# Deferred post-mixer normalisation: residual stream held scaled by the mixer RMS through the FFN norm, then restored on GpSimd

A Trainium2 kernel in raw Bass, reviewed for correctness before it was run.

## The reference

~~~python
import jax, jax.numpy as jnp
from jax import lax
import numpy as np
D_MODEL = 2048
BATCH = 1
SEQ = 256
DEPTH = 1
DEC_BATCH = 8
DEC_SEQ = 1
PAST_LEN = 2048
PAGE_SIZE = 128
HEAD_DIM = 64
N_HEADS_A = 16
N_KV_A = 2
G_A = N_HEADS_A // N_KV_A
N_HEADS_B = 16
D_A = N_HEADS_A * HEAD_DIM
D_B = N_HEADS_B * HEAD_DIM
D_MIX = D_A + D_B
D_IN = D_A + 2 * N_KV_A * HEAD_DIM + 3 * D_B
WINDOW_A = 128
DILATIONS = ((128, 1), (512, 4), (2048, 16))
WINDOW_B_MAX = 2048
ROT_DIM = HEAD_DIM // 4
ROPE_THETA = 500000.0
D_FF = 5632
CONV_W = 3
BLOCK = 128
EPS = 1e-6
NEG = -1e30
kernel_name = 'hymba_swa_sink_dilated_convffn_step'
def _rms_norm(x, g):
    xf = x.astype(jnp.float32)
    y = xf * lax.rsqrt(jnp.mean(xf * xf, axis=-1, keepdims=True) + EPS)
    return (y * g.astype(jnp.float32)).astype(x.dtype)
def _rope(x, pos):
    half = ROT_DIM // 2
    inv = ROPE_THETA ** (-jnp.arange(half, dtype=jnp.float32) * (2.0 / ROT_DIM))
    ang = pos.astype(jnp.float32)[:, None] * inv[None, :]
    shape = (ang.shape[0],) + (1,) * (x.ndim - 3) + (half,)
    c = jnp.cos(ang).reshape(shape)
    s = jnp.sin(ang).reshape(shape)
    xr = x[..., :ROT_DIM].astype(jnp.float32)
    x1, x2 = xr[..., :half], xr[..., half:]
    rot = jnp.concatenate([x1 * c - x2 * s, x2 * c + x1 * s], axis=-1).astype(x.dtype)
    return jnp.concatenate([rot, x[..., ROT_DIM:]], axis=-1)
def _project(h, w_in, pos):
    N, L, _ = h.shape
    z = h @ w_in
    cuts = list(np.cumsum([D_A, N_KV_A * HEAD_DIM, N_KV_A * HEAD_DIM, D_B, D_B]))
    qa, ka, va, qb, kb, vb = jnp.split(z, cuts, axis=-1)
    qa = _rope(qa.reshape(N, L, N_KV_A, G_A, HEAD_DIM), pos)
    ka = _rope(ka.reshape(N, L, N_KV_A, HEAD_DIM), pos)
    va = va.reshape(N, L, N_KV_A, HEAD_DIM)
    qb = _rope(qb.reshape(N, L, N_HEADS_B, HEAD_DIM), pos)
    kb = _rope(kb.reshape(N, L, N_HEADS_B, HEAD_DIM), pos)
    vb = vb.reshape(N, L, N_HEADS_B, HEAD_DIM)
    return qa, ka, va, qb, kb, vb
def _banded(q, k, v, max_dist):
    N, L, Hk, G, Dh = q.shape
    nb = -(-L // BLOCK)
    Lp = nb * BLOCK
    pad = Lp - L
    qf = jnp.pad(q.astype(jnp.float32), ((0, 0), (0, pad), (0, 0), (0, 0), (0, 0)))
    kf = jnp.pad(k.astype(jnp.float32), ((0, 0), (0, pad), (0, 0), (0, 0)))
    vf = jnp.pad(v.astype(jnp.float32), ((0, 0), (0, pad), (0, 0), (0, 0)))
    qb = qf.reshape(N, nb, BLOCK, Hk, G, Dh)
    kb = kf.reshape(N, nb, BLOCK, Hk, Dh)
    vb = vf.reshape(N, nb, BLOCK, Hk, Dh)
    kk = jnp.concatenate([jnp.pad(kb, ((0, 0), (1, 0), (0, 0), (0, 0), (0, 0)))[:, :-1], kb], axis=2)
    vv = jnp.concatenate([jnp.pad(vb, ((0, 0), (1, 0), (0, 0), (0, 0), (0, 0)))[:, :-1], vb], axis=2)
    s = jnp.einsum('nbqhgd,nbkhd->nbhgqk', qb, kk) * (HEAD_DIM ** -0.5)
    blk = jnp.arange(nb)[:, None, None]
    qi = jnp.arange(BLOCK)[None, :, None]
    kj = jnp.arange(2 * BLOCK)[None, None, :]
    dist = BLOCK + qi - kj
    kpos = (blk - 1) * BLOCK + kj
    valid = (dist >= 0) & (dist <= max_dist) & (kpos >= 0)
    s = jnp.where(valid[None, :, None, None], s, NEG)
    m = jnp.max(s, axis=-1)
    p = jnp.exp(s - m[..., None])
    l = jnp.sum(p, axis=-1)
    num = jnp.einsum('nbhgqk,nbkhd->nbqhgd', p, vv).reshape(N, Lp, Hk, G, Dh)[:, :L]
    m = m.transpose(0, 1, 4, 2, 3).reshape(N, Lp, Hk, G)[:, :L]
    l = l.transpose(0, 1, 4, 2, 3).reshape(N, Lp, Hk, G)[:, :L]
    return num, m, l
def _local_sample(q, k_all, v_all, qpos, kpos, max_dist):
    s = jnp.einsum('nqhgd,nkhd->nhgqk', q.astype(jnp.float32), k_all.astype(jnp.float32)) * (HEAD_DIM ** -0.5)
    dist = qpos[:, None] - kpos[None, :]
    valid = (dist >= 0) & (dist <= max_dist)
    s = jnp.where(valid, s, NEG)
    m = jnp.max(s, axis=-1)
    p = jnp.exp(s - m[..., None])
    l = jnp.sum(p, axis=-1)
    num = jnp.einsum('nhgqk,nkhd->nqhgd', p, v_all.astype(jnp.float32))
    return num, m.transpose(0, 3, 1, 2), l.transpose(0, 3, 1, 2)
def _sink_normalise(num, m, l, sink):
    sink = sink.astype(jnp.float32)
    m2 = jnp.maximum(m, sink)
    a = jnp.exp(m - m2)
    den = l * a + jnp.exp(sink - m2)
    return num * (a / den)[..., None]
def _dilated_prompt(q, k, v, window, dil):
    N, L, H, Dh = q.shape
    Ld = L // dil
    def fold(t):
        return t.reshape(N, Ld, dil, H, Dh).transpose(0, 2, 1, 3, 4).reshape(N * dil, Ld, H, Dh)
    num, m, l = _banded(fold(q)[:, :, :, None], fold(k), fold(v), window // dil)
    num = num[:, :, :, 0].reshape(N, dil, Ld, H, Dh).transpose(0, 2, 1, 3, 4).reshape(N, L, H, Dh)
    m = m[..., 0].reshape(N, dil, Ld, H).transpose(0, 2, 1, 3).reshape(N, L, H)
    l = l[..., 0].reshape(N, dil, Ld, H).transpose(0, 2, 1, 3).reshape(N, L, H)
    return num, m, l
def _dilated_sample(q, k_all, v_all, n_buf, window, dil):
    S = q.shape[1]
    nj = window // dil + 1
    idx = n_buf + jnp.arange(S)[:, None] - dil * jnp.arange(nj)[None, :]
    valid = idx >= 0
    idx = jnp.maximum(idx, 0)
    kg = k_all[:, idx].astype(jnp.float32)
    vg = v_all[:, idx].astype(jnp.float32)
    s = jnp.einsum('nqhd,nqjhd->nqhj', q.astype(jnp.float32), kg) * (HEAD_DIM ** -0.5)
    s = jnp.where(valid[None, :, None, :], s, NEG)
    m = jnp.max(s, axis=-1)
    p = jnp.exp(s - m[..., None])
    l = jnp.sum(p, axis=-1)
    num = jnp.einsum('nqhj,nqjhd->nqhd', p, vg)
    return num, m, l
def _merge_dilations(parts):
    m_star = jnp.max(jnp.stack([p[1] for p in parts]), axis=0)
    num = sum(jnp.exp(p[1] - m_star)[..., None] * p[0] for p in parts)
    den = sum(jnp.exp(p[1] - m_star) * p[2] for p in parts)
    return num / den[..., None]
def _mixer_and_ffn(x, o_a, o_b, prev_conv, w_out, g_out_a, g_out_b, g_post_mix, g_pre_ffn, g_post_ffn,
                   w_gate, w_up, conv_w, conv_b, w_down):
    N, L, _ = x.shape
    dt = x.dtype
    o = jnp.concatenate([_rms_norm(o_a.reshape(N, L, D_A).astype(dt), g_out_a),
                         _rms_norm(o_b.reshape(N, L, D_B).astype(dt), g_out_b)], axis=-1)
    x = x + _rms_norm(o @ w_out, g_post_mix).astype(dt)
    h = _rms_norm(x, g_pre_ffn)
    u = h @ w_gate
    up = h @ w_up
    u_pad = jnp.concatenate([prev_conv.astype(u.dtype), u], axis=1)
    c = conv_b + sum(conv_w[j] * u_pad[:, j:j + L] for j in range(CONV_W))
    y = (jax.nn.gelu(c, approximate=True) * up) @ w_down
    x = x + _rms_norm(y, g_post_ffn).astype(dt)
    return x, u_pad[:, L:]
def _layer_prompt(x, w_in, w_out, attn_sinks, g_out_a, g_out_b, g_pre_mix, g_post_mix, g_pre_ffn, g_post_ffn,
                  w_gate, w_up, conv_w, conv_b, w_down):
    N, L, _ = x.shape
    pos = jnp.arange(L, dtype=jnp.int32)
    h = _rms_norm(x, g_pre_mix)
    qa, ka, va, qb, kb, vb = _project(h, w_in, pos)
    num, m, l = _banded(qa, ka, va, WINDOW_A)
    o_a = _sink_normalise(num, m, l, attn_sinks)
    o_b = _merge_dilations([_dilated_prompt(qb, kb, vb, w, d) for w, d in DILATIONS])
    prev = jnp.zeros((N, CONV_W - 1, D_FF), x.dtype)
    x, conv_state = _mixer_and_ffn(x, o_a, o_b, prev, w_out, g_out_a, g_out_b, g_post_mix, g_pre_ffn,
                                   g_post_ffn, w_gate, w_up, conv_w, conv_b, w_down)
    na = min(WINDOW_A, L)
    nbf = min(WINDOW_B_MAX, L)
    return x, (ka[:, L - na:], va[:, L - na:], kb[:, L - nbf:], vb[:, L - nbf:], conv_state)
def _layer_sample(x, c_a_k, c_a_v, c_b_k, c_b_v, c_conv, w_in, w_out, attn_sinks, g_out_a, g_out_b,
                  g_pre_mix, g_post_mix, g_pre_ffn, g_post_ffn, w_gate, w_up, conv_w, conv_b, w_down):
    N, S, _ = x.shape
    pos = PAST_LEN + jnp.arange(S, dtype=jnp.int32)
    h = _rms_norm(x, g_pre_mix)
    qa, ka, va, qb, kb, vb = _project(h, w_in, pos)
    na = c_a_k.shape[1]
    ka_all = jnp.concatenate([c_a_k.astype(ka.dtype), ka], axis=1)
    va_all = jnp.concatenate([c_a_v.astype(va.dtype), va], axis=1)
    kpos = PAST_LEN - na + jnp.arange(na + S, dtype=jnp.int32)
    num, m, l = _local_sample(qa, ka_all, va_all, pos, kpos, WINDOW_A)
    o_a = _sink_normalise(num, m, l, attn_sinks)
    nbf = c_b_k.shape[1]
    kb_all = jnp.concatenate([c_b_k.astype(kb.dtype), kb], axis=1)
    vb_all = jnp.concatenate([c_b_v.astype(vb.dtype), vb], axis=1)
    o_b = _merge_dilations([_dilated_sample(qb, kb_all, vb_all, nbf, w, d) for w, d in DILATIONS])
    x, conv_state = _mixer_and_ffn(x, o_a, o_b, c_conv, w_out, g_out_a, g_out_b, g_post_mix, g_pre_ffn,
                                   g_post_ffn, w_gate, w_up, conv_w, conv_b, w_down)
    return x, (ka, va, kb, vb, conv_state)
def setup_inputs(seed: int = 0) -> dict:
    key = jax.random.key(seed)
    ks = jax.random.split(key, 24)
    def nrm(k, shape, scale):
        return jax.random.normal(k, shape, jnp.float32) * scale
    na = min(WINDOW_A, PAST_LEN)
    nbf = min(WINDOW_B_MAX, PAST_LEN)
    return {
        'x_prompt': nrm(ks[0], (BATCH, SEQ, D_MODEL), 1.0),
        'x_sample': nrm(ks[1], (DEC_BATCH, DEC_SEQ, D_MODEL), 1.0),
        'cache_a_k': nrm(ks[2], (DEPTH, DEC_BATCH, na, N_KV_A, HEAD_DIM), 1.0),
        'cache_a_v': nrm(ks[3], (DEPTH, DEC_BATCH, na, N_KV_A, HEAD_DIM), 1.0),
        'cache_b_k': nrm(ks[4], (DEPTH, DEC_BATCH, nbf, N_HEADS_B, HEAD_DIM), 1.0),
        'cache_b_v': nrm(ks[5], (DEPTH, DEC_BATCH, nbf, N_HEADS_B, HEAD_DIM), 1.0),
        'state_conv': nrm(ks[6], (DEPTH, DEC_BATCH, CONV_W - 1, D_FF), 1.0),
        'w_in': nrm(ks[7], (DEPTH, D_MODEL, D_IN), D_MODEL ** -0.5),
        'w_out': nrm(ks[8], (DEPTH, D_MIX, D_MODEL), D_MIX ** -0.5),
        'attn_sinks': nrm(ks[9], (DEPTH, N_KV_A, G_A), 0.5),
        'g_out_a': 1.0 + nrm(ks[10], (DEPTH, D_A), 0.05),
        'g_out_b': 1.0 + nrm(ks[11], (DEPTH, D_B), 0.05),
        'g_pre_mix': 1.0 + nrm(ks[12], (DEPTH, D_MODEL), 0.05),
        'g_post_mix': 1.0 + nrm(ks[13], (DEPTH, D_MODEL), 0.05),
        'g_pre_ffn': 1.0 + nrm(ks[14], (DEPTH, D_MODEL), 0.05),
        'g_post_ffn': 1.0 + nrm(ks[15], (DEPTH, D_MODEL), 0.05),
        'w_gate': nrm(ks[16], (DEPTH, D_MODEL, D_FF), D_MODEL ** -0.5),
        'w_up': nrm(ks[17], (DEPTH, D_MODEL, D_FF), D_MODEL ** -0.5),
        'conv_w': nrm(ks[18], (DEPTH, CONV_W, D_FF), CONV_W ** -0.5),
        'conv_b': nrm(ks[19], (DEPTH, D_FF), 0.02),
        'w_down': nrm(ks[20], (DEPTH, D_FF, D_MODEL), D_FF ** -0.5),
    }
def reference(x_prompt, x_sample, cache_a_k, cache_a_v, cache_b_k, cache_b_v, state_conv, w_in, w_out,
              attn_sinks, g_out_a, g_out_b, g_pre_mix, g_post_mix, g_pre_ffn, g_post_ffn, w_gate, w_up,
              conv_w, conv_b, w_down):
    xp, xs = x_prompt, x_sample
    outs_p = [[] for _ in range(5)]
    outs_s = [[] for _ in range(5)]
    for i in range(DEPTH):
        lw = (w_in[i], w_out[i], attn_sinks[i], g_out_a[i], g_out_b[i], g_pre_mix[i], g_post_mix[i],
              g_pre_ffn[i], g_post_ffn[i], w_gate[i], w_up[i], conv_w[i], conv_b[i], w_down[i])
        xp, st_p = _layer_prompt(xp, *lw)
        xs, st_s = _layer_sample(xs, cache_a_k[i], cache_a_v[i], cache_b_k[i], cache_b_v[i], state_conv[i], *lw)
        for j in range(5):
            outs_p[j].append(st_p[j])
            outs_s[j].append(st_s[j])
    sp = [jnp.stack(o, axis=0) for o in outs_p]
    ss = [jnp.stack(o, axis=0) for o in outs_s]
    return (xp, xs, sp[0], sp[1], sp[2], sp[3], sp[4], ss[0], ss[1], ss[2], ss[3], ss[4])
_drawn_inputs = setup_inputs
def setup_inputs(seed=0):
    import zlib
    import numpy as np
    out = dict(_drawn_inputs(seed))
    spreads = {}
    factors = {'attn_sinks': 4.401, 'conv_b': 4.979}
    for name, (base, spread) in spreads.items():
        noise = np.random.default_rng([zlib.crc32(name.encode()), seed]).standard_normal(out[name].shape)
        drawn = base * np.exp(spread * noise) if base else spread * noise
        out[name] = __import__('jax').numpy.asarray(drawn.astype(out[name].dtype))
    for name, factor in factors.items():
        out[name] = (out[name] * factor).astype(out[name].dtype)
    return out
~~~

## The kernel before

This version passed the check below.

Parts that the change does not touch are left out, as marked.

~~~python
from contextlib import ExitStack
import numpy as np
import concourse.bass as bass
from concourse import mybir
F32 = mybir.dt.float32
F32R = mybir.dt.float32r
ALU = mybir.AluOpType
ACT = mybir.ActivationFunctionType
AX = mybir.AxisListType
P = 128
D_MODEL, D_FF = 2048, 5632
HD, H_A, KV_A, H_B = 64, 16, 2, 16
SEQ, NDEC, PAST = 256, 8, 2048
TOK = SEQ + NDEC
ROW = 320
GROW = 288
STEP = 8
ROT, THETA, EPS = 16, 500000.0, 1e-6
SCALE = HD ** -0.5
WINDOW_A = 128
DILATIONS = ((128, 1), (512, 4), (2048, 16))
NEG = 1e30
MT = D_MODEL // P
OT = 8
FT = D_FF // P
CH = 1024
RING = 4
G_IN = 17
G_OUT = D_MODEL // 256
G_FF = D_FF // 256
N_IN, N_OUTA, N_OUTB, N_GU, N_DOWN = G_IN * 4, G_OUT * 2, G_OUT * 2, G_FF * 8, 2 * FT
CHUNKS = N_IN + N_OUTA + N_OUTB + N_GU + N_DOWN
SUMS = MT // 2 - 1
OUT_V = 6
QT = TOK // 4
ADD_PE = ((2, 7), (3, 0), (4, 1), (5, 2), (6, 7), (7, 0))
ADD_DVE = (0, 4, 5)
STORES = ((0, 1, 1), (1, 2, 2), (2, 4, 2), (12, 14, 1), (4, 6, 2), (8, 10, 2), (6, 8, 2), (14, 16, 1), (10, 11, 1), (11, 12, 2))
STEPS = N_IN + N_OUTA
N_ATT = STEPS
B_OUTB = STEPS
B_GU = B_OUTB + N_OUTB
B_DOWN = B_GU + N_GU
KEYS_B = 320
KB = KEYS_B + 1
KA = WINDOW_A + 1
PIECE = 4
PIECES = HD // PIECE
ON_DVE = 2
KSPLIT_A = ((0, 65), (65, KA))
C_GPM, C_GQM, C_GPF, C_GQF = 0, 16, 32, 48
C_GOUT = 64
C_SINK = 80
C_SROW = C_SINK + H_A
C_CW = C_SROW + 1
C_CB = C_CW + 3 * FT
C_ST = C_CB + FT
N_PAR = C_ST + FT * 16
T_COS, T_SIN, T_MA, T_MB, T_MD = 0, TOK, 2 * TOK, 2 * TOK + 384, 2 * TOK + 768
N_TAB = T_MD + KB
SWAP = list(range(8, 16)) + list(range(0, 8)) + list(range(16, 32))
# ... lines 62 to 66 left out
GROUPS = groups_in()
GI = {(kind, t): gi for gi, (kind, t, _) in enumerate(GROUPS)}
PAIRS = 16
FIRST = 8
WARM = 12
X_PARTS = ((0, 2), (2, 4), (4, 8), (8, 12), (12, 16))
# ... lines 73 to 78 left out
K_STEPS = (26, 28, 31, 33, 35, 37, 39, 41)
V_STEPS = (43, 46, 47, 50, 51, 54, 55, 58, 59, 62, 63, 66, 67, 70, 71, 72)
K_SLOT = (0, 1, 2, 0, 1, 2, 0, 1)
V_SLOT = (4, 5, 0, 1, 2, 3, 4, 5, 2, 3, 4, 5, 2, 3, 4, 5)
# ... lines 83 to 135 left out
PLAN = make_plan()
MISC = [s for n in sorted(PLAN) for s in PLAN[n]
# ... lines 138 to 140 left out
class Line:
    def __init__(self, eng, sem):
        self.eng, self.sem, self.n, self.at = eng, sem, 0, 0
    def do(self, ins):
        ins.then_inc(self.sem, 1)
        self.n += 1
        return self.n
    def need(self, n):
        self.eng.wait_ge(self.sem, self.at + n)
    def step(self, ins):
        self.need(self.do(ins))
    def loop(self, i, per):
        self.at, self.start, self.per = i * per, self.n, per
    def end(self, trips):
        assert self.n - self.start == self.per
        self.at = 0
        self.n = self.start + trips * self.per
def build(nc, d):
    ctx = ExitStack()
    with ctx:
        def sem(name):
            return ctx.enter_context(nc.semaphore(name))
        def sb(name, shape, dt=F32, into=ctx):
            return into.enter_context(nc.sbuf_tensor(name, shape, dt))
# ... lines 165 to 180 left out
        with ExitStack() as att:
# ... lines 182 to 203 left out
            QK = sa("QK", [P, P])
# ... lines 205 to 214 left out
            PT = sa("PT", [P, 2, 384])
# ... lines 216 to 219 left out
            with ExitStack() as a2:
                xsq = sb("xsq", [P, MT, TOK], F32, a2)
            with ExitStack() as a2:
                KtA = sb("KtA", [P, NDEC, KA], F32, a2)
                VtA = sb("VtA", [65, 2, NDEC, P], F32, a2)
                aP = sb("aP", [P, KA], F32, a2)
                aPT = sb("aPT", [65, 256], F32, a2)
            with ExitStack() as a2:
                K2 = sb("K2", [P, NDEC, KEYS_B], F32, a2)
                sb("align_k", [P, 912], F32, a2)
                K1 = sb("K1", [P, NDEC, KEYS_B], F32, a2)
            Kt = (K0, K1, K2)
            Vt = [k[:, PIECE * c:PIECE * c + PIECE] for k in Kt for c in range(2)]
        NU = SEQ + 2 + 3 * NDEC
        with ExitStack() as ffn:
            with ExitStack() as over:
                sqx = sb("sqx", [P, MT, TOK], F32, over)
            sb("align_g", [P, 16], F32, ffn)
            gg = sb("gg", [P, FT * 2 * GROW + 2 * STEP], F32R, ffn)
            steps = gg[:, 0:2 * (2 * GROW + STEP)].rearrange("p (k c) -> p k c", k=2)
            level = gg[:, 2 * STEP:].rearrange("p (k c) -> p k c", k=FT)
            U = sb("U", [P, 2, NU], F32, ffn)
            cv = sb("cv", [P, 2, NU - 2], F32, ffn)
            ge = sb("ge", [P, 2, TOK], F32, ffn)
            up = sb("up", [P, 2, TOK], F32, ffn)
            cp = sb("cp", [P, FT, 2], F32, ffn)
            sq, sqa = ge, up
# ... lines 247 to 262 left out
        ps = ctx.enter_context(nc.psum_tensor("ps", [P, 8, 512], F32))
        B_S, B_T, B_M = 4, 6, 7
# ... lines 265 to 298 left out
        v_row, v_prod, v_sum = sem("v_row"), sem("v_prod"), sem("v_sum")
        self_arg, self_exp, o_rows = sem("self_arg"), sem("self_exp"), sem("o_rows")
        norm_a = sem("norm_a")
        squares_ready = sem("squares_ready")
        o_normed, oh_ready, o1_ready, o2_ready = sem("o_normed"), sem("oh_ready"), sem("o1_ready"), sem("o2_ready")
        aq_ready = sem("aq_ready")
        a_min, a_exp, a_p, aV_done = sem("a_min"), sem("a_exp"), sem("a_p"), sem("aV_done")
        b_exp = sem("b_exp")
        ysq_ready, ysq_used = sem("ysq_ready"), sem("ysq_used")
        x1_ready, h2h_ready, h2l_ready = sem("x1_ready"), sem("h2h_ready"), sem("h2l_ready")
        sum_ready = sem("sum_ready")
        rB_ready = sem("rB_ready")
        state_ready, u_ready, tap_ready, conv_ready = (sem(n) for n in ("state_ready", "u_ready", "tap_ready", "conv_ready"))
        u_kept = sem("u_kept")
        gelu_ready, up_taken, g_ready, gh_ready, gl_ready = (
            sem(n) for n in ("gelu_ready", "up_taken", "g_ready", "gh_ready", "gl_ready"))
        down_done = sem("down_done")
        down_v = sem("down_v")
        out_ready = [sem(f"out_ready{c}") for c in range(MT // 2)]
        ysq2_ready = sem("ysq2_ready")
        quarters_ready, part_ready, rP_ready = sem("quarters_ready"), sem("part_ready"), sem("rP_ready")
        yg_ready, sqx_ready = sem("yg_ready"), sem("sqx_ready")
        rS_ready, zr_ready, pe_out = (sem(n) for n in ("rS_ready", "zr_ready", "pe_out"))
        y_tile, y_last, ysum_ready, ypart_ready = (sem(n) for n in ("y_tile", "y_last", "ysum_ready", "ypart_ready"))
# ... lines 323 to 330 left out
        def _(sp):
# ... lines 332 to 336 left out
            def load_x(c):
                k0, k1 = X_PARTS[c]
                sp.dma_start(xT[:, k0:k1], d["x"][:, k0:k1]).then_inc(x_landed[c], 16)
            def load_in(n):
                g, c = part_in(n)
# ... lines 342 to 377 left out
            for j0, j1, n in STORES:
                sp.wait_ge(out_ready[j0 // 2], n)
                sp.dma_start(d["out_y"][:, j0:j1], yT[:, j0:j1]).then_inc(stored, 16)
            sp.wait_ge(stored, 16 * len(STORES))
        @block.scalar
        def _(act):
            line = Line(act, act_line)
            def split(c):
                n, slot, lap = c
                act.wait_ge(raw_landed[slot], lap * 16 + 16)
                if not isinstance(n, int) or n >= RING:
                    act.wait_ge(weights_used, n - (RING - 1))
                nc.scalar.copy(wh[:, slot], raw[:, slot]).then_inc(hi_ready, 1)
            def free_misc(ins):
                ins.then_inc(misc_free, 1)
            def stage(kind, *a):
# ... lines 394 to 401 left out
                elif kind == "vtr":
                    T, = a
# ... lines 404 to 406 left out
                    if T == 4:
                        nc.scalar.copy(vnA[:], ps[:, B_M, 0:256].rearrange("p (b c) -> p b c", b=2)).then_inc(misc_free, 1)
                    else:
                        nc.scalar.copy(vn[:, T % 2], ps[:, B_M].rearrange("p (b c) -> p b c", b=2)).then_inc(misc_free, 1)
                elif kind == "vdec":
                    act.wait_ge(misc_ready, misc(kind) + 1)
                    nc.scalar.copy(vdec[:], ps[0:NDEC, B_M, 0:P]).then_inc(misc_free, 1)
                elif kind == "S":
                    p, = a
                    for h in range(2):
# ... lines 417 to 421 left out
                        nc.scalar.activation(Sm[:, hd % 4, P:384], Sm[:, hd % 4, P:384], ACT.Exp, scale=-1.0,
                                             bias=m[:, 1:2], accum_out=ll[:, p % 2, h, 1:2]).then_inc(exp_ready, 1)
                    if p < 8:
                        act.wait_ge(sinkarg_ready, p + 1)
                        nc.scalar.activation(es[:, p % 2], es[:, p % 2], ACT.Exp).then_inc(sinkexp_ready, 1)
                elif kind == "T":
                    p, h = a
                    act.wait_ge(pt_ready, 2 * p + h + 1)
                    if p:
                        act.wait_ge(pv_ready, p)
                    nc.scalar.copy(PT[:, h], ps[:, B_T, 0:384]).then_inc(pt_copied, 1)
                elif kind == "O":
                    p, = a
# ... lines 435 to 442 left out
                elif kind == "aR":
                    act.wait_ge(misc_ready, misc(kind, *a) + 1)
                    line.do(nc.scalar.copy(aPT[0:65, 0:128], ps[0:65, B_M, 0:128]))
                    nc.scalar.copy(aPT[0:64, 128:256], ps[0:64, B_M, 128:256]).then_inc(misc_free, 1)
                elif kind == "aV":
                    act.wait_ge(misc_ready, misc(kind, *a) + 1)
                    nc.scalar.copy(oR[:], ps[:, B_M, 0:256]).then_inc(misc_free, 1)
                elif kind == "bP":
                    act.wait_ge(misc_free, misc("bS", OT - 1) + 1)
                    nc.scalar.activation(bP[:], bP[:], ACT.Exp, scale=-1.0, bias=bmn, accum_out=bl).then_inc(b_exp, 1)
                elif kind == "va":
                    i, = a
# ... lines 455 to 486 left out
                elif kind == "N":
                    X, q = a
                    act.wait_ge(misc_ready, misc(kind, *a) + 1)
                    c = SEQ if (X, q) == (1, 0) else TOK
                    nc.scalar.copy(part[:, q, 0:c], ps[:, B_M, 0:c]).then_inc(misc_free, 1)
                elif kind == "NF":
                    X, = a
                    act.wait_ge(misc_ready, misc(kind, *a) + 1)
                    nc.scalar.activation(rms[:], ps[:, B_M, 0:TOK], ACT.Sqrt, bias=eps[:],
                                         scale=1.0 / (32 * OT * P)).then_inc(misc_free, 1)
                elif kind == "G":
                    X, j0, j1 = a
# ... lines 499 to 501 left out
                    for j in range(j0, j1):
                        act.wait_ge(o_normed, OT * X + j + 1)
                        dst = hh[:, j] if X else oBh[:, j]
                        nc.scalar.activation(dst, oT[X][:, j], ACT.Copy,
                                             scale=par[:, C_GOUT + 8 * X + j:C_GOUT + 8 * X + j + 1]).then_inc(oh_ready, 1)
            act.dma_start(par[:, 0:C_CW], d["par"][:, 0:C_CW]).then_inc(gains_landed, 16)
            act.wait_ge(const_ready, 1)
            line.do(nc.scalar.activation(small[:, 100:101], eps[:], ACT.Sqrt))
            act.wait_ge(gains_landed, 16)
            def high(c):
                act.wait_ge(x_landed[c], 16)
                for j in range(*X_PARTS[c]):
                    nc.scalar.activation(hh[:, j], xT[:, j], ACT.Copy,
                                         scale=par[:, C_GPM + j:C_GPM + j + 1]).then_inc(xh_ready, 1)
            def square_x(q):
                nc.scalar.activation(xsq[:, 4 * q:4 * q + 4], xT[:, 4 * q:4 * q + 4], ACT.Square).then_inc(xsq_act, 1)
            def split_half(n, half):
                cols = slice(CH // 2 * half, CH // 2 * (half + 1))
                act.wait_ge(raw_landed[n], 16)
                nc.scalar.copy(wh[:, n, cols], raw[:, n, cols]).then_inc(hi_ready if half else half_hi, 1)
            high(0)
            split_half(0, 0)
# ... lines 524 to 569 left out
            for m in range(2):
                act.wait_ge(y_last, m + 1)
                nc.scalar.activation(cv[:, m, 0:TOK], yT[:, MT - 2 + m], ACT.Square).then_inc(ysq_ready, 1)
                if m == 0:
                    act.wait_ge(ysum_ready, 1)
                    nc.scalar.activation(rms[:], ps[:, B_M, 0:TOK], ACT.Copy, scale=1.0 / 32).then_inc(ypart_ready, 1)
                    split(chunk(B_OUTB, G_OUT // 2 - 1, 4, 6))
            act.wait_ge(ysq_ready, G_OUT + 1)
            for j in (MT - 2, MT - 1):
                ins = nc.scalar.activation(yT[:, j], yT[:, j], ACT.Copy, scale=par[:, C_GQM + j:C_GQM + j + 1])
                if j == MT - 2:
                    line.do(ins)
                else:
                    ins.then_inc(yg_ready, 1)
            act.wait_ge(sum_ready, 1)
            nc.scalar.activation(rms[:], ps[:, B_M, 0:TOK], ACT.Sqrt, bias=eps[:], scale=1.0 / D_MODEL).then_inc(norm_a, 1)
            split(chunk(B_GU, 0, 8, 3))
            splits = ((), (4, 5), (6, 7), (8, 9))
            for q in range(MT // 4):
                for j in range(4 * q, 4 * q + 4):
                    act.wait_ge(x1_ready, j + 1 if j < 2 else j // 2 + 2)
                    nc.scalar.activation(hh[:, j], xT[:, j], ACT.Copy,
                                         scale=par[:, C_GPF + j:C_GPF + j + 1]).then_inc(h2h_ready, 1)
                for jj in (2 * q, 2 * q + 1):
                    nc.scalar.activation(sqx[:, 2 * jj:2 * jj + 2], xT[:, 2 * jj:2 * jj + 2],
                                         ACT.Square).then_inc(sqx_ready, 1)
                for c in splits[q]:
                    split(chunk(B_GU, 0, 8, c))
            split(chunk(B_GU, 0, 8, 10))
            act.wait_ge(sum_ready, 2)
            nc.scalar.copy(rms[:], ps[:, B_M, 0:TOK]).then_inc(norm_a, 1)
            split(chunk(B_GU, 0, 8, 11))
            act.wait_ge(sum_ready, 3)
            nc.scalar.activation(rms[:], ps[:, 6, 0:TOK], ACT.Sqrt, bias=eps[:],
                                 scale=1.0 / (32 * D_MODEL)).then_inc(norm_a, 1)
            def ffn_gate(i, at):
                for j in {0: (), 1: (6,)}.get(at, (3, 4, 5, 6)):
                    split(chunk(B_GU, i, 8, j))
                act.wait_ge(u_ready, i + 1)
                for k in range(2):
                    nc.scalar.activation(cv[:, k], U[:, k, 0:NU - 2], ACT.Identity,
                                         scale=par[:, bass.ds(i * 2 + (C_CW + k), 1)],
                                         bias=par[:, bass.ds(i * 2 + (C_CB + k), 1)]).then_inc(tap_ready, 1)
                split(chunk(B_GU, i, 8, 12 if at == 0 else 7))
                act.wait_ge(conv_ready, i + 1)
                line.do(nc.scalar.activation(ge[:, :, 0:SEQ], cv[:, :, 0:SEQ], ACT.Gelu_apprx_tanh))
                nc.scalar.activation(ge[:, :, SEQ:TOK], cv[:, :, SEQ + 2:NU - 2:3], ACT.Gelu_apprx_tanh).then_inc(gelu_ready, 1)
                for j in (13,) if at == 0 else (8, 9, 10):
                    split(chunk(B_GU, i, 8, j))
                act.wait_ge(g_ready, i + 1)
                nc.scalar.copy(hidden(0, i), up[:]).then_inc(gh_ready, 1)
            ffn_gate(0, 0)
            ffn_gate(1, 1)
            line.loop(0, 1)
            with act.Fori(0, G_FF - 2) as i:
                line.loop(i, 1)
                ffn_gate(i + 2, 2)
            line.end(G_FF - 2)
            line.step(nc.scalar.activation(sq[:, 0, 0:1], eps[:], ACT.Sqrt))
            for half in range(2):
                with act.Fori(0, FT // 4 - half) as i:
                    for j in range(4):
                        split(chunk(B_DOWN + FT * half, i, 4, j + 3))
                if half == 1:
                    split(chunk(B_DOWN + FT, FT // 4 - 1, 4, 3))
                for m in range(8):
# ... lines 636 to 640 left out
                    if half == 1 and m == 6:
                        act.wait_ge(quarters_ready, 1)
                        nc.scalar.activation(rms[:], ps[:, 4, 0:TOK], ACT.Copy, scale=1.0 / 32).then_inc(part_ready, 1)
            act.wait_ge(sum_ready, 4)
            nc.scalar.activation(rms[:, 0:QT], ps[:, 5, 0:QT], ACT.Sqrt, bias=eps[:], scale=1.0 / D_MODEL).then_inc(norm_a, 1)
            act.wait_ge(rP_ready, 2)
            nc.scalar.copy(rB[:], ps[:, 5, 0:TOK]).then_inc(rS_ready, 1)
            for n, (j, bank) in enumerate(ADD_PE):
                act.wait_ge(pe_out, n + 1)
                nc.scalar.copy(yT[:, j], ps[:, bank, 0:TOK]).then_inc(out_ready[j // 2], 1)
        @block.vector
        def _(dve):
            line = Line(dve, dve_line)
            V = nc.vector
            def split(c):
                n, slot, _ = c
                dve.wait_ge(hi_ready, n + 1)
                V.tensor_tensor(wl[:, slot], raw[:, slot], wh[:, slot].bitcast(F32), ALU.subtract).then_inc(lo_ready, 1)
            def wide(x, n=2):
                return x.unsqueeze(1).to_broadcast([x.shape[0], n, x.shape[1]])
            def rotate(dst, src, n, scale):
                cos, sin = wide(tab[:, T_COS:T_COS + TOK], n), wide(tab[:, T_SIN:T_SIN + TOK], n)
                line.do(V.scalar_tensor_tensor(r1[:, 0:n], src, scale, cos, ALU.mult, ALU.mult))
                line.do(V.stream_shuffle(sh[:, 0:n], src, SWAP))
                if n == 1:
                    V.tensor_tensor(vT[:, 0], ps[:, 1, 0:TOK], rB[:], ALU.mult).then_inc(kv_taken, 1)
                line.need(line.n)
                line.step(V.scalar_tensor_tensor(sh[:, 0:n], sh[:, 0:n], scale, sin, ALU.mult, ALU.mult))
                return V.tensor_tensor(dst, r1[:, 0:n], sh[:, 0:n], ALU.add)
            def evac(gi):
# ... lines 671 to 707 left out
                else:
                    dve.wait_ge(v_stored, 16 * (t + 1))
                    dve.wait_ge(misc_ready, (misc("vtr", t - 1) if t else misc("vdec")) + 1)
                    if t:
                        dve.wait_ge(vsel_ready, 4 * t)
                    V.tensor_tensor(vT[:], src, wide(rB[:]), ALU.mult).then_inc(evac_done, 1)
            def stage(kind, *a):
                if kind == "evac":
# ... lines 716 to 822 left out
                elif kind == "G":
                    X, j0, j1 = a
                    for j in range(j0, j1):
                        V.tensor_tensor(oT[X][:, j], oT[X][:, j], rms[:], ALU.mult).then_inc(o_normed, 1)
                    for j in range(j0, j1):
                        dve.wait_ge(o_normed, OT * X + j + 1)
                        dve.wait_ge(oh_ready, OT * X + j + 1)
                        hi, lo = (hh[:, j], hh[:, OT + j]) if X else (oBh[:, j], oBl[:, j])
                        V.scalar_tensor_tensor(lo, oT[X][:, j], par[:, C_GOUT + 8 * X + j:C_GOUT + 8 * X + j + 1],
                                               hi.bitcast(F32), ALU.mult, ALU.subtract).then_inc(o2_ready if X else o1_ready, 1)
            V.memset(eps[:], EPS).then_inc(const_ready, 1)
            V.memset(ones[:], 1.0).then_inc(const_ready, 1)
            dve.wait_ge(gains_landed, 16)
# ... lines 836 to 873 left out
            def out_b(i, g):
# ... lines 875 to 878 left out
                y2 = yT[:, bass.ds(i * 4 + 2 * g, 2)]
                V.tensor_tensor(y2, ps[:, b:b + 2, 0:TOK], y2, ALU.add).then_inc(evac_done, 1)
            with dve.Fori(0, G_OUT // 2 - 1) as i:
                for g in range(2):
# ... lines 883 to 886 left out
            for m in range(2):
                if m == 0:
                    dve.wait_ge(y_tile, 1)
                else:
                    dve.wait_ge(weights_used, B_OUTB + N_OUTB)
                y1 = yT[:, MT - 2 + m]
                V.tensor_tensor(y1, ps[:, 2 * ((G_IN + G_OUT + 1) % 2) + m, 0:TOK], y1, ALU.add).then_inc(y_last, 1)
            split(chunk(B_GU, 0, 8, 2))
            dve.wait_ge(norm_a, 1)
            V.reciprocal(rB[:], rms[:]).then_inc(rB_ready, 1)
            dve.wait_ge(rB_ready, 1)
            def low(j):
                dve.wait_ge(h2h_ready, j + 1)
                V.scalar_tensor_tensor(hl[:, j], xT[:, j], par[:, C_GPF + j:C_GPF + j + 1],
                                       hh[:, j].bitcast(F32), ALU.mult, ALU.subtract).then_inc(h2l_ready, 1)
            def residual(j0, j1):
                y2, x2 = yT[:, j0:j1], xT[:, j0:j1]
                line.step(V.tensor_tensor(y2, y2, wide(rB[:], j1 - j0), ALU.mult))
                V.tensor_tensor(x2, x2, y2, ALU.add).then_inc(x1_ready, 1)
            dve.wait_ge(yg_ready, G_OUT - 1)
            residual(0, 1)
            residual(1, 2)
            residual(2, 4)
            for j in range(4):
                low(j)
            for q in range(1, MT // 4):
                if q == 3:
                    dve.wait_ge(yg_ready, G_OUT)
                residual(4 * q, 4 * q + 2)
                residual(4 * q + 2, 4 * q + 4)
                if q > 1:
                    split(chunk(B_GU, 0, 8, 2 * q))
                for j in range(4 * q, 4 * q + 4):
                    low(j)
                split(chunk(B_GU, 0, 8, 2 * q + 1))
            for j in (8, 9, 10):
                split(chunk(B_GU, 0, 8, j))
            dve.wait_ge(norm_a, 3)
            V.reciprocal(rB[:], rms[:]).then_inc(rB_ready, 1)
            dve.wait_ge(rB_ready, 2)
            def ffn(i, at):
                for j in {0: (), 1: (5,)}.get(at, (2, 3, 4, 5)):
                    split(chunk(B_GU, i, 8, j))
                g = 4 if at == 1 else 0
                dve.wait_ge(weights_used, i * 8 + (B_GU + (7 if at == 0 else 4)))
                dve.wait_ge(state_ready, i + 1)
                line.do(V.tensor_tensor(U[:, :, 2:2 + SEQ], ps[:, g:g + 2, 0:SEQ], wide(rB[:, 0:SEQ]), ALU.mult))
                V.tensor_tensor(U_dec[:, :, :, 2], ps[:, g:g + 2, SEQ:TOK], wide(rB[:, SEQ:TOK]), ALU.mult).then_inc(u_ready, 1)
                if at == 0:
                    dve.wait_ge(weights_used, B_GU + 8)
                    V.tensor_tensor(up[:], ps[:, 2:4, 0:TOK], wide(rB[:]), ALU.mult).then_inc(up_taken, 1)
                split(chunk(B_GU, i, 8, 11 if at == 0 else 6))
                dve.wait_ge(tap_ready, i * 2 + 2)
                for tap in (1, 2):
# ... lines 941 to 950 left out
                if at == 0:
                    split(chunk(B_GU, 0, 8, 12))
                else:
                    for j in (7, 8, 9):
                        split(chunk(B_GU, i, 8, j))
                    dve.wait_ge(weights_used, i * 8 + (B_GU + 8))
                    V.tensor_tensor(up[:], ps[:, 2:4, 0:TOK], wide(rB[:]), ALU.mult).then_inc(up_taken, 1)
                dve.wait_ge(up_taken, i + 1)
                dve.wait_ge(gelu_ready, i + 1)
                V.tensor_tensor(up[:], up[:], ge[:], ALU.mult).then_inc(g_ready, 1)
                dve.wait_ge(g_ready, i + 1)
                dve.wait_ge(gh_ready, i + 1)
                V.tensor_tensor(hidden(1, i), up[:], hidden(0, i).bitcast(F32),
                                ALU.subtract).then_inc(gl_ready, 1)
            ffn(0, 0)
            ffn(1, 1)
            with dve.Fori(0, G_FF - 2) as i:
                line.loop(i, 4)
                ffn(i + 2, 2)
            line.end(G_FF - 2)
            for half in range(2):
                with dve.Fori(0, FT // 4 - half) as i:
                    for j in range(4):
                        split(chunk(B_DOWN + FT * half, i, 4, j + 2))
                if half == 1:
                    for j in range(2):
                        split(chunk(B_DOWN + FT, FT // 4 - 1, 4, j + 2))
                for m in range(8):
                    dve.wait_ge(ysq2_ready, 8 * half + m + 1)
                    j = 8 * half + m
                    V.tensor_scalar(yT[:, j], ps[:, (m + 4) % 8, 0:TOK], par[:, C_GQF + j:C_GQF + j + 1], None,
                                    ALU.mult).then_inc(down_v, 1)
            dve.wait_ge(norm_a, 4)
            line.step(V.reciprocal(rms[:, P:P + QT], rms[:, 0:QT]))
            V.tensor_tensor(rB[:].rearrange("p (q c) -> p q c", q=4), wide(rms[:, P:P + QT], 4),
                            ident[:, 0:P:32].unsqueeze(2).to_broadcast([P, 4, QT]), ALU.mult).then_inc(rB_ready, 1)
            dve.wait_ge(down_v, MT)
            dve.wait_ge(rP_ready, 1)
            inv = ps[:, 6, 0:TOK]
            def out_pair(at):
                jj = ADD_DVE[at]
                for k, bank in enumerate((4, 3)):
                    if at:
                        dve.wait_ge(out_ready[ADD_DVE[at - 1]], k + 1)
                    n = line.do(V.tensor_tensor(ps[:, bank, 0:TOK], yT[:, 2 * jj + k], inv, ALU.mult))
                for k, bank in enumerate((4, 3)):
                    line.need(n - 1 + k)
                    V.tensor_tensor(yT[:, 2 * jj + k], ps[:, bank, 0:TOK], xT[:, 2 * jj + k], ALU.add).then_inc(out_ready[jj], 1)
            out_pair(0)
            for j0, j1 in ((2, 3), (3, 4), (4, 6), (6, 8)):
                yz = yT[:, j0:j1]
                V.tensor_tensor(yz, yz, wide(inv, j1 - j0), ALU.mult).then_inc(zr_ready, j1 - j0)
            out_pair(1)
            out_pair(2)
        @block.gpsimd
        def _(pool):
            line = Line(pool, pool_line)
            G = nc.gpsimd
# ... lines 1009 to 1117 left out
            with pool.Fori(0, G_OUT - 2) as i:
                pool.wait_ge(ysq_ready, i + 1)
                pool.wait_ge(ysq_used, i + 1)
                G.tensor_tensor(sqa[:], sqa[:], sq[:], ALU.add).then_inc(ysq_used, 1)
            pool.wait_ge(sum_ready, 1)
            line.step(G.memset(U[:], 0.0))
            def window(i):
                if not isinstance(i, int) or i > 0:
                    pool.wait_ge(conv_ready, i)
                    pool.wait_ge(u_kept, i)
                state = par[:, bass.ds(i * 32 + C_ST, 32)].rearrange("p (k s c) -> p k s c", k=2, c=2)
                G.tensor_copy(U_dec[:, :, :, 0:2], state).then_inc(state_ready, 1)
                pool.wait_ge(u_ready, i + 1)
                line.do(G.tensor_copy(cp[:, bass.ds(i * 2, 2)], U[:, :, SEQ:SEQ + 2]))
                G.tensor_copy(state, U_dec[:, :, :, 1:3]).then_inc(u_kept, 1)
            window(0)
            with pool.Fori(0, G_FF - 1) as i:
                line.loop(i, 1)
                window(i + 1)
            line.end(G_FF - 1)
            pool.wait_ge(u_kept, G_FF)
            G.dma_start(d["out_cp"], cp[:]).then_inc(other_stored, 16)
            G.dma_start(d["out_cd"], par[:, C_ST:]).then_inc(other_stored, 16)
            pool.wait_ge(gl_ready, G_FF)
            clear_squares()
            for k in range(MT // 4):
                pool.wait_ge(ysq2_ready, 2 * k + 2)
                pool.wait_ge(ysq_used, SUMS + 1 + k)
                G.tensor_tensor(sqa[:], sqa[:], ysq[:, 2 * k:2 * k + 2], ALU.add).then_inc(ysq_used, 1)
            pool.wait_ge(rS_ready, 1)
            for jj in range(OUT_V, MT // 2):
                y2, x2 = yT[:, 2 * jj:2 * jj + 2], xT[:, 2 * jj:2 * jj + 2]
                line.step(G.tensor_tensor(y2, y2, rB[:].unsqueeze(1).to_broadcast([P, 2, TOK]), ALU.mult))
                G.tensor_tensor(y2, y2, x2, ALU.add).then_inc(out_ready[jj], 1)
            pool.wait_ge(other_stored, 48)
            pool.wait_ge(kv_stored[0], 32)
# ... lines 1154 to 1156 left out
        def _(pe):
# ... lines 1158 to 1191 left out
            def stage(kind, *a):
# ... lines 1193 to 1198 left out
                elif kind == "ss2":
                    take_misc(kind, *a)
                    nc.tensor.matmul(ps[:, B_M, 0:TOK], ones[:], rms[:], start=True, stop=True).then_inc(misc_ready, 1)
                elif kind == "vtr":
                    T, = a
# ... lines 1204 to 1331 left out
                elif kind == "NF":
                    X, = a
# ... lines 1334 to 1336 left out
                    ins.then_inc(misc_ready, 1)
            def hold_clock(n):
                for k in range(n):
                    nc.tensor.matmul(ps[:, 4, 0:P], ones[:], ones[:], start=True, stop=True)
# ... lines 1341 to 1390 left out
                    for j, x in enumerate((sqa[:, 0], sqa[:, 1], sq[:, 0], sq[:, 1])):
                        ins = nc.tensor.matmul(ps[32 * j:32 * j + 32, B_M, 0:TOK], ones[:, 0:32], x, start=True, stop=True)
                    ins.then_inc(ysum_ready, 1)
            pe.wait_ge(ypart_ready, 1)
            nc.tensor.matmul(ps[:, B_M, 0:TOK], ones[:], rms[:], start=True, stop=False)
            for m in range(2):
                pe.wait_ge(ysq_ready, G_OUT + m)
                ins = nc.tensor.matmul(ps[:, B_M, 0:TOK], ones[:], cv[:, m, 0:TOK], start=False, stop=m == 1)
            ins.then_inc(sum_ready, 1)
            hold_clock(16)
            def gate_first(c, kt0, first, last):
                n, slot, _ = c
                pe.wait_ge(lo_ready, n + 1)
                for k in range(4):
                    pe.wait_ge(h2h_ready, kt0 + k + 1)
                    for m in range(2):
                        w = 256 * k + P * m
                        nc.tensor.matmul(ps[:, m, 0:TOK], wh[:, slot, w:w + P], hh[:, kt0 + k], start=first and k == 0, stop=False)
                        nc.tensor.matmul(ps[:, m, 0:TOK], wl[:, slot, w:w + P], hh[:, kt0 + k], start=False, stop=False)
                for k in range(4):
                    pe.wait_ge(h2l_ready, kt0 + k + 1)
                    for m in range(2):
                        w = 256 * k + P * m
                        ins = nc.tensor.matmul(ps[:, m, 0:TOK], wh[:, slot, w:w + P], hl[:, kt0 + k], start=False, stop=last and k == 3)
                ins.then_inc(weights_used, 1)
            for c in range(8):
                if c == 6:
                    pe.wait_ge(sqx_ready, 4)
                    quarter_sums(sqx, 0)
                    quarter_sums(sqx, 1)
                if c % 2 == 0:
                    gate_first(chunk(B_GU, 0, 8, c), 4 * (c // 2), c == 0, c == 6)
                else:
                    gemm(chunk(B_GU, 0, 8, c), 2, hh, hl, 4 * (c // 2), c == 1, c == 7)
            pe.wait_ge(sqx_ready, 8)
            quarter_sums(sqx, 2)
            quarter_sums(sqx, 3).then_inc(sum_ready, 1)
            def ffn(i, bank):
                if bank == 0:
                    pe.wait_ge(u_ready, i)
                for c in range(4):
                    gemm(chunk(B_GU, i, 8, c), bank, hh, hl, 4 * c, c == 0, c == 3)
                    if bank and c == 0:
                        pe.wait_ge(norm_a, 2)
                        nc.tensor.matmul(ps[:, 6, 0:TOK], ones[:], rms[:], start=True, stop=True).then_inc(sum_ready, 1)
                pe.wait_ge(up_taken, i)
                for c in range(4):
                    gemm(chunk(B_GU, i, 8, 4 + c), 2, hh, hl, 4 * c, c == 0, c == 3)
            ffn(1, 4)
            with pe.Fori(0, G_FF - 2) as i:
                ffn(i + 2, 0)
            def down(c, kt, first, last, half):
                n, slot, _ = c
                pe.wait_ge(lo_ready, n + 1)
                for m in range(8):
                    if first and half == 0 and m == 4:
                        pe.wait_ge(u_ready, G_FF)
                    if first and half == 0 and m == 6:
                        pe.wait_ge(up_taken, G_FF)
                    if first and half == 1:
                        pe.wait_ge(down_v, m + 1)
# ... lines 1452 to 1455 left out
            for half in range(2):
# ... lines 1457 to 1466 left out
                if half == 0:
                    pe.wait_ge(gl_ready, G_FF)
                for j in range(4 if half == 0 else 2):
                    down(chunk(base, FT // 4 - 1, 4, j), FT - 4 + j, False, j == 3, half)
# ... lines 1471 to 1500 left out
            pe.wait_ge(part_ready, 1)
            sum_by_token_quarters(rms, False, False)
            pe.wait_ge(ysq2_ready, MT)
            sum_by_token_quarters(ysq[:, MT - 1], False, True).then_inc(sum_ready, 1)
            def add_x(n):
                j, bank = ADD_PE[n]
                nc.tensor.matmul(ps[:, bank, 0:TOK], ident[:], xT[:, j], start=True, stop=False)
            def add_y(n):
                j, bank = ADD_PE[n]
                pe.wait_ge(zr_ready, j - ADD_PE[0][0] + 1)
                nc.tensor.matmul(ps[:, bank, 0:TOK], ident[:], yT[:, j], start=False, stop=True).then_inc(pe_out, 1)
            pe.wait_ge(down_v, MT - 3)
            add_x(0)
            add_x(1)
            pe.wait_ge(rB_ready, 3)
            for bank in (6, 5):
                nc.tensor.matmul(ps[:, bank, 0:TOK], ones[:], rB[:], start=True, stop=True).then_inc(rP_ready, 1)
            pe.wait_ge(down_v, MT)
            add_x(2)
            add_y(0)
            add_x(3)
            for n in (1, 2, 3):
                add_y(n)
            for n in (4, 5):
# ... lines 1525 to 1555 left out
def kernel(**inputs):
# ... lines 1557 to 1570 left out
    arrays["par"] = asc(np.concatenate([
        cols(v["g_pre_mix"][0], MT), cols(v["g_post_mix"][0], MT), cols(v["g_pre_ffn"][0], MT),
        cols(v["g_post_ffn"][0], MT), cols(v["g_out_a"][0], OT), cols(v["g_out_b"][0], OT),
        np.broadcast_to(sinks, (P, H_A)), np.tile(sinks, NDEC)[:, None],
# ... lines 1575 to 1599 left out
    d = {n: nc.dram_tensor("in_" + n, a.shape, F32, kind="ExternalInput").ap() for n, a in arrays.items()}
    d.update({n: nc.dram_tensor(n, s, F32, kind="ExternalOutput").ap() for n, s in outs.items()})
# ... lines 1602 to 1619 left out
~~~

## The change

The residual after the mixer is computed as z = x·r + y, with r the RMS of the mixer output, so no reciprocal stands between the RMS and the residual. The pre-FFN norm ignores the per-token scale except in its epsilon, so EPS·r² is added to the partial sums of z² before the final cross-partition matmul. GpSimd later multiplies xT by 1/r, during the first two FFN groups, so the last residual sees the true x1. A new buffer `rms1` holds r, and then 1/r, in memory that the FFN hidden buffer takes over later.

~~~diff
--- before.py
+++ after.py
@@ -233,8 +233,9 @@
         NU = SEQ + 2 + 3 * NDEC
         with ExitStack() as ffn:
             with ExitStack() as over:
                 sqx = sb("sqx", [P, MT, TOK], F32, over)
+                rms1 = sb("rms1", [P, TOK], F32, over)
             sb("align_g", [P, 16], F32, ffn)
             gg = sb("gg", [P, FT * 2 * GROW + 2 * STEP], F32R, ffn)
             steps = gg[:, 0:2 * (2 * GROW + STEP)].rearrange("p (k c) -> p k c", k=2)
             level = gg[:, 2 * STEP:].rearrange("p (k c) -> p k c", k=FT)
@@ -304,9 +305,10 @@
         aq_ready = sem("aq_ready")
         a_min, a_exp, a_p, aV_done = sem("a_min"), sem("a_exp"), sem("a_p"), sem("aV_done")
         b_exp = sem("b_exp")
         ysq_ready, ysq_used = sem("ysq_ready"), sem("ysq_used")
-        x1_ready, h2h_ready, h2l_ready = sem("x1_ready"), sem("h2h_ready"), sem("h2l_ready")
+        z_ready, h2h_ready, h2l_ready = sem("z_ready"), sem("h2h_ready"), sem("h2l_ready")
+        eps_added, r1_ready, x1_kept = sem("eps_added"), sem("r1_ready"), sem("x1_kept")
         sum_ready = sem("sum_ready")
         rB_ready = sem("rB_ready")
         state_ready, u_ready, tap_ready, conv_ready = (sem(n) for n in ("state_ready", "u_ready", "tap_ready", "conv_ready"))
         u_kept = sem("u_kept")
@@ -581,28 +583,25 @@
                     line.do(ins)
                 else:
                     ins.then_inc(yg_ready, 1)
             act.wait_ge(sum_ready, 1)
-            nc.scalar.activation(rms[:], ps[:, B_M, 0:TOK], ACT.Sqrt, bias=eps[:], scale=1.0 / D_MODEL).then_inc(norm_a, 1)
+            nc.scalar.activation(rms1[:], ps[:, B_M, 0:TOK], ACT.Sqrt, bias=eps[:], scale=1.0 / D_MODEL).then_inc(norm_a, 1)
             split(chunk(B_GU, 0, 8, 3))
             splits = ((), (4, 5), (6, 7), (8, 9))
             for q in range(MT // 4):
                 for j in range(4 * q, 4 * q + 4):
-                    act.wait_ge(x1_ready, j + 1 if j < 2 else j // 2 + 2)
+                    act.wait_ge(z_ready, j + 1 if j < 2 else j // 2 + 2)
                     nc.scalar.activation(hh[:, j], xT[:, j], ACT.Copy,
                                          scale=par[:, C_GPF + j:C_GPF + j + 1]).then_inc(h2h_ready, 1)
                 for jj in (2 * q, 2 * q + 1):
                     nc.scalar.activation(sqx[:, 2 * jj:2 * jj + 2], xT[:, 2 * jj:2 * jj + 2],
                                          ACT.Square).then_inc(sqx_ready, 1)
                 for c in splits[q]:
                     split(chunk(B_GU, 0, 8, c))
             split(chunk(B_GU, 0, 8, 10))
-            act.wait_ge(sum_ready, 2)
-            nc.scalar.copy(rms[:], ps[:, B_M, 0:TOK]).then_inc(norm_a, 1)
             split(chunk(B_GU, 0, 8, 11))
             act.wait_ge(sum_ready, 3)
-            nc.scalar.activation(rms[:], ps[:, 6, 0:TOK], ACT.Sqrt, bias=eps[:],
-                                 scale=1.0 / (32 * D_MODEL)).then_inc(norm_a, 1)
+            nc.scalar.activation(rms[:], ps[:, 6, 0:TOK], ACT.Sqrt, scale=1.0 / (32 * D_MODEL)).then_inc(norm_a, 1)
             def ffn_gate(i, at):
                 for j in {0: (), 1: (6,)}.get(at, (3, 4, 5, 6)):
                     split(chunk(B_GU, i, 8, j))
                 act.wait_ge(u_ready, i + 1)
@@ -619,8 +618,9 @@
                 act.wait_ge(g_ready, i + 1)
                 nc.scalar.copy(hidden(0, i), up[:]).then_inc(gh_ready, 1)
             ffn_gate(0, 0)
             ffn_gate(1, 1)
+            act.wait_ge(x1_kept, MT // 2)
             line.loop(0, 1)
             with act.Fori(0, G_FF - 2) as i:
                 line.loop(i, 1)
                 ffn_gate(i + 2, 2)
@@ -892,18 +892,16 @@
                 y1 = yT[:, MT - 2 + m]
                 V.tensor_tensor(y1, ps[:, 2 * ((G_IN + G_OUT + 1) % 2) + m, 0:TOK], y1, ALU.add).then_inc(y_last, 1)
             split(chunk(B_GU, 0, 8, 2))
             dve.wait_ge(norm_a, 1)
-            V.reciprocal(rB[:], rms[:]).then_inc(rB_ready, 1)
-            dve.wait_ge(rB_ready, 1)
             def low(j):
                 dve.wait_ge(h2h_ready, j + 1)
                 V.scalar_tensor_tensor(hl[:, j], xT[:, j], par[:, C_GPF + j:C_GPF + j + 1],
                                        hh[:, j].bitcast(F32), ALU.mult, ALU.subtract).then_inc(h2l_ready, 1)
             def residual(j0, j1):
                 y2, x2 = yT[:, j0:j1], xT[:, j0:j1]
-                line.step(V.tensor_tensor(y2, y2, wide(rB[:], j1 - j0), ALU.mult))
-                V.tensor_tensor(x2, x2, y2, ALU.add).then_inc(x1_ready, 1)
+                line.step(V.tensor_tensor(x2, x2, wide(rms1[:], j1 - j0), ALU.mult))
+                V.tensor_tensor(x2, x2, y2, ALU.add).then_inc(z_ready, 1)
             dve.wait_ge(yg_ready, G_OUT - 1)
             residual(0, 1)
             residual(1, 2)
             residual(2, 4)
@@ -918,13 +916,18 @@
                     split(chunk(B_GU, 0, 8, 2 * q))
                 for j in range(4 * q, 4 * q + 4):
                     low(j)
                 split(chunk(B_GU, 0, 8, 2 * q + 1))
-            for j in (8, 9, 10):
+            line.do(V.scalar_tensor_tensor(rB[:], rms1[:], EPS * D_MODEL / 4, rms1[:], ALU.mult, ALU.mult))
+            for j in (8, 9):
                 split(chunk(B_GU, 0, 8, j))
-            dve.wait_ge(norm_a, 3)
+            line.need(line.n)
+            dve.wait_ge(sum_ready, 2)
+            V.tensor_tensor(rms[:], ps[:, B_M, 0:TOK], rB[:], ALU.add).then_inc(eps_added, 1)
+            split(chunk(B_GU, 0, 8, 10))
+            dve.wait_ge(norm_a, 2)
             V.reciprocal(rB[:], rms[:]).then_inc(rB_ready, 1)
-            dve.wait_ge(rB_ready, 2)
+            dve.wait_ge(rB_ready, 1)
             def ffn(i, at):
                 for j in {0: (), 1: (5,)}.get(at, (2, 3, 4, 5)):
                     split(chunk(B_GU, i, 8, j))
                 g = 4 if at == 1 else 0
@@ -962,9 +965,11 @@
                 dve.wait_ge(gh_ready, i + 1)
                 V.tensor_tensor(hidden(1, i), up[:], hidden(0, i).bitcast(F32),
                                 ALU.subtract).then_inc(gl_ready, 1)
             ffn(0, 0)
+            V.reciprocal(rms1[:], rms1[:]).then_inc(r1_ready, 1)
             ffn(1, 1)
+            dve.wait_ge(x1_kept, MT // 2)
             with dve.Fori(0, G_FF - 2) as i:
                 line.loop(i, 4)
                 ffn(i + 2, 2)
             line.end(G_FF - 2)
@@ -979,9 +984,9 @@
                     dve.wait_ge(ysq2_ready, 8 * half + m + 1)
                     j = 8 * half + m
                     V.tensor_scalar(yT[:, j], ps[:, (m + 4) % 8, 0:TOK], par[:, C_GQF + j:C_GQF + j + 1], None,
                                     ALU.mult).then_inc(down_v, 1)
-            dve.wait_ge(norm_a, 4)
+            dve.wait_ge(norm_a, 3)
             line.step(V.reciprocal(rms[:, P:P + QT], rms[:, 0:QT]))
             V.tensor_tensor(rB[:].rearrange("p (q c) -> p q c", q=4), wide(rms[:, P:P + QT], 4),
                             ident[:, 0:P:32].unsqueeze(2).to_broadcast([P, 4, QT]), ALU.mult).then_inc(rB_ready, 1)
             dve.wait_ge(down_v, MT)
@@ -1129,13 +1134,24 @@
                 G.tensor_copy(U_dec[:, :, :, 0:2], state).then_inc(state_ready, 1)
                 pool.wait_ge(u_ready, i + 1)
                 line.do(G.tensor_copy(cp[:, bass.ds(i * 2, 2)], U[:, :, SEQ:SEQ + 2]))
                 G.tensor_copy(state, U_dec[:, :, :, 1:3]).then_inc(u_kept, 1)
+            def keep_x1(j0, j1):
+                for jj in range(j0, j1):
+                    x2 = xT[:, 2 * jj:2 * jj + 2]
+                    G.tensor_tensor(x2, x2, rms1[:].unsqueeze(1).to_broadcast([P, 2, TOK]), ALU.mult).then_inc(x1_kept, 1)
+                pool.wait_ge(x1_kept, j1)
             window(0)
-            with pool.Fori(0, G_FF - 1) as i:
+            pool.wait_ge(r1_ready, 1)
+            pool.wait_ge(h2l_ready, MT)
+            pool.wait_ge(sqx_ready, MT // 2)
+            keep_x1(0, MT // 4)
+            window(1)
+            keep_x1(MT // 4, MT // 2)
+            with pool.Fori(0, G_FF - 2) as i:
                 line.loop(i, 1)
-                window(i + 1)
-            line.end(G_FF - 1)
+                window(i + 2)
+            line.end(G_FF - 2)
             pool.wait_ge(u_kept, G_FF)
             G.dma_start(d["out_cp"], cp[:]).then_inc(other_stored, 16)
             G.dma_start(d["out_cd"], par[:, C_ST:]).then_inc(other_stored, 16)
             pool.wait_ge(gl_ready, G_FF)
@@ -1396,9 +1412,9 @@
             for m in range(2):
                 pe.wait_ge(ysq_ready, G_OUT + m)
                 ins = nc.tensor.matmul(ps[:, B_M, 0:TOK], ones[:], cv[:, m, 0:TOK], start=False, stop=m == 1)
             ins.then_inc(sum_ready, 1)
-            hold_clock(16)
+            hold_clock(8)
             def gate_first(c, kt0, first, last):
                 n, slot, _ = c
                 pe.wait_ge(lo_ready, n + 1)
                 for k in range(4):
@@ -1430,9 +1446,9 @@
                     pe.wait_ge(u_ready, i)
                 for c in range(4):
                     gemm(chunk(B_GU, i, 8, c), bank, hh, hl, 4 * c, c == 0, c == 3)
                     if bank and c == 0:
-                        pe.wait_ge(norm_a, 2)
+                        pe.wait_ge(eps_added, 1)
                         nc.tensor.matmul(ps[:, 6, 0:TOK], ones[:], rms[:], start=True, stop=True).then_inc(sum_ready, 1)
                 pe.wait_ge(up_taken, i)
                 for c in range(4):
                     gemm(chunk(B_GU, i, 8, 4 + c), 2, hh, hl, 4 * c, c == 0, c == 3)
@@ -1511,9 +1527,9 @@
                 nc.tensor.matmul(ps[:, bank, 0:TOK], ident[:], yT[:, j], start=False, stop=True).then_inc(pe_out, 1)
             pe.wait_ge(down_v, MT - 3)
             add_x(0)
             add_x(1)
-            pe.wait_ge(rB_ready, 3)
+            pe.wait_ge(rB_ready, 2)
             for bank in (6, 5):
                 nc.tensor.matmul(ps[:, bank, 0:TOK], ones[:], rB[:], start=True, stop=True).then_inc(rP_ready, 1)
             pe.wait_ge(down_v, MT)
             add_x(2)
~~~

## The check

The check is the build for the chip, then a run in the instruction-level simulator with its race detector on. The run must end, and the outputs must be finite and agree with the reference within bounds. The ways it can end:

A. it passes
B. a data race: two accesses to the same memory (SBUF, PSUM or DRAM) that nothing orders, a PSUM bank conflict among them
C. a semaphore race: a wait that different increments can meet, or an increment or clear that is not ordered with a wait and can change what the wait sees
D. deadlock or hang: instructions wait on each other for ever, whether the build finds the cycle, the simulator stops, or the run times out
E. NaN or inf turns up in an output or on the way
F. wrong values: finite, but they differ from the reference by more than the check allows
G. a read of memory that was never written or still holds another tile's data, or an access out of bounds
H. the build refuses the kernel: no space, an operand or instruction that the hardware rules do not allow, or a check of the builder such as low-precision accumulation
I. the chip stops the program with an error

## The review, before the run

**Algebra.** x1 = z/r, so norm(x1) = z / sqrt(mean z² + EPS·r²).
- `quarter_sums` leaves four partial sums, each repeated on 32 partitions. The ones matmul therefore yields 32·Σz².
- The added term is `EPS * D_MODEL / 4`·r² on 128 partitions, which sums to 32·EPS·D_MODEL·r². After `scale=1.0 / (32 * D_MODEL)` this is EPS·r².
- Dropping `bias=eps[:]` from that Sqrt is therefore right. Other activations in the file already omit the bias.

**`rms1` memory, the riskiest place.** It follows `sqx`, at bytes 16896..17952 from the region start.
- `gg` starts at byte 64, and level row k at 128 + 2304k. Row 7 (16256..18560) is the first to overlap, and it belongs to hidden group 3.
- Groups 0 and 1 end below byte 9400, so the static `ffn` calls are clear of `rms1`.
- ACT and DVE both execute `wait_ge(x1_kept, MT // 2)` before their loops, so groups 2 and up follow Pool's last read.
- The definition of `hidden` is not shown; this relies on it following `level`.
- The first write to `rms1` waits for `sum_ready` 1, behind all out-projection matmuls. An attention-era reader of those bytes ordered only later is conceivable. The hidden writes already covered most of the same bytes, and the visible code between adds no wait on attention DMAs.

**`rms1` accesses.**
- ACT writes it; DVE reads after `norm_a` 1.
- DVE inverts it in place after `ffn(0, 0)`. Its own earlier reads were awaited through `line.step` and `line.need`.
- Pool reads after `r1_ready`.

**`xT`.**
- Pool overwrites it after `h2l_ready` MT (all DVE `low` reads, each behind the ACT high copy) and `sqx_ready` 8 (ACT squares).
- Later readers: DVE waited on `x1_kept`, PE inherits that through `down_v`, and Pool waits on itself in `keep_x1`.

**`rms` and `rB`.**
- DVE's `eps_added` write to `rms` follows `sum_ready` 2, so PE's earlier read of `rms` is complete.
- PE reads `rms` after `eps_added`. ACT rewrites it after `sum_ready` 3.
- `rB` first holds EPS·r², awaited by `line.need(line.n)`. The reciprocal replaces it after `norm_a` 2, which implies the add finished.

**PSUM.** DVE reads bank 7 after `sum_ready` 2. PE next works in banks 4, 5, 2, 3 and 6, and first touches bank 7 again in `down`, after its own `eps_added` wait. Bank 6 is read by ACT before `norm_a` 2 and `u_ready`, as before.

**Counts.**
- `z_ready` reaches 9; the largest ACT wait is 14//2+2 = 9.
- `norm_a` is now 1, 2, 3 and is awaited as 1, 2, 3.
- `rB_ready` is 1, 2; PE waits for 2.
- `sum_ready` keeps 1..4.
- `x1_kept` is 4, then 8.
- Pool runs windows 0, 1 and 20 loop trips, so `u_kept` reaches 22 and its line count is unchanged.
- Each of these semaphores has one incrementing engine.

**Deadlock.**
- DVE reaches `eps_added` after splits 8 and 9, which need chunks 4 and 5 used.
- `sum_ready` 2 needs chunk 7, whose low part DVE has already produced.
- ACT's split 11 also needs only chunk 7.
- PE's wait after chunk 8 is therefore met, then `sum_ready` 3, then `norm_a` 2.
- `r1_ready` follows `ffn(0, 0)`, which needs only `window(0)`.
- `ffn(1, 1)` needs `state_ready` 2, given after the first `keep_x1`. The second `keep_x1` needs only `u_ready` 2. There is no cycle.

**Numerics.** r is about 1, so z is well scaled. Multiplying by r and then by 1/r costs a few fp32 ulps. All of `rms1` is written before it is read.

**Build.** Three more semaphores are used, and the `over` overlay stays smaller than `gg`. The operand forms already occur elsewhere. `hold_clock(8)` changes only timing.

Least trust: the reuse of the `rms1` bytes, before its first write and at hidden group 3.

A 0.87, B 0.06, C 0.01, D 0.02, E 0.005, F 0.02, G 0.005, H 0.01, I 0.00

Forecast: A

## The result

The version passed the check. It also gave the right result on a Trainium2 chip.

## Why

The run passed, so the simulator's race detector reported nothing in it. The ordering below is read from the code. No run with a part left out is shown, so every slip named here is not run.

**Bytes of `rms1`.** `sqx` takes 16·264·4 = 16896 bytes, so `rms1` occupies 16896..17952 of the overlay. If `hidden` follows `level`, row 7 (16256..18560) is the first to touch it, and that row belongs to group 3. Groups 0 and 1 are therefore clear. DVE's in-place `V.reciprocal(rms1[:], rms1[:])` after `ffn(0, 0)` and Pool's reads during group 1 still find their data. Had `rms1` been declared ahead of `sqx`, it would have started at byte 0. On the same reading, group 0's hidden rows would then have overwritten it before the reciprocal.

**Later groups.** Two paths order them behind Pool.
- Both ACT and DVE run `wait_ge(x1_kept, MT // 2)` before their loops.
- Pool passes `pool.wait_ge(x1_kept, j1)` with j1 = 8 before `window(2)`. That window gives `state_ready` its third increment, which DVE's `ffn(2)` waits for before it writes U. ACT then waits for `u_ready` 3.

Dropping the two explicit waits alone would, by this reading, leave the order intact. Moving the second `keep_x1` behind `window(3)` as well would break it, since group 3 is the first to reach these bytes; behind `window(2)` it would still precede the fourth `state_ready`.

**`xT`.** Pool scales it in place after `pool.wait_ge(h2l_ready, MT)` and `pool.wait_ge(sqx_ready, MT // 2)`. Those close DVE's `low` reads, ACT's copies (each `low` waits on `h2h_ready`) and ACT's squares. By this reading `r1_ready` already implies the squares: it follows `norm_a` 2, which ACT gives after `sum_ready` 3, and PE gives that after `pe.wait_ge(sqx_ready, 8)`. The second wait states the order directly. At the end PE's `add_x` follows `down_v`, which DVE raises only after its own `x1_kept` wait.

**The epsilon.** x1 = z/r, so the norm needs mean z² + EPS·r². The partial sums are repeated over 32 partitions. The added `EPS * D_MODEL / 4` summed over 128 partitions gives 32·EPS·D_MODEL, and `scale=1.0 / (32 * D_MODEL)` removes exactly that factor. Keeping `bias=eps[:]` would have counted epsilon twice.

**PE and DVE around `eps_added`.** In PE's order, `sum_ready` 2 comes first, then chunk 8, then `pe.wait_ge(eps_added, 1)`. In DVE's order, splits 8 and 9 come first, then the wait for `sum_ready` 2, then the add. PE needs DVE's split 8, and DVE needs nothing from PE beyond `sum_ready` 2, so both proceed. Had DVE also done split 12 before the add, it would have waited for ACT's split 12. That sits in `ffn_gate(0, 0)`, behind ACT's wait for `sum_ready` 3, which PE gives only after `eps_added`. That order would close a cycle.

**Counts.** `norm_a` loses one increment, and its later waits move from 3 and 4 to 2 and 3. PE's final `rB_ready` wait moves from 3 to 2. A wait left at `norm_a` 4 would never be met.

**Not settled.** The definition of `hidden` and the last attention-era readers of the `rms1` bytes lie in lines left out. For those, the clean run is the only evidence. How much accuracy the multiply by r and later by 1/r costs was not measured beyond meeting the bounds.

## On a chip

A simulator pass does not by itself show that the chip keeps the same-engine orders: the Trainium skill's page on VectorE says a back-to-back read-after-write without a semaphore can read stale data, and here `line.step`, `line.need` and the wait for `rB_ready` 1 supply the waits in the changed DVE code. This version did give the right result on a Trainium2 chip. Nothing shown says how many chip runs were made.

## The review in hindsight

The forecast was right. The deciding step was placing `rms1` by bytes: "Row 7 (16256..18560) is the first to overlap, and it belongs to hidden group 3". That turned a vague worry about reused memory into one group number, which the `x1_kept` waits cover. The epsilon factor was also worked out rather than trusted, and the deadlock paragraph used the right chunk numbers.

One real omission: the review credits only "ACT and DVE both execute `wait_ge(x1_kept, MT // 2)` before their loops". Pool's own `pool.wait_ge(x1_kept, j1)` ahead of `window(2)` already orders the same accesses through `state_ready` and `u_ready`. Seeing that second path would have supported less doubt on letter B for group 3. The doubt about attention-era readers before the first write could not be closed from the lines shown, and the review named it as a place of least trust.

## What to carry to other kernels

When a new buffer is overlaid on memory that a later phase fills piece by piece, compute the byte range, find the first piece that reaches it, and check that the last reader is ordered before that piece. When a normalisation is deferred, carry the scale through the epsilon term and count how often each partial sum is repeated before the cross-partition matmul. When one increment of a shared counter is removed, renumber every later wait on it on every engine.
